# A change to a kernel

A Trainium2 kernel in raw Bass. Each change is traced through the code before it is run; then its result is given, and at the end why.

## The inputs

From the reference program:

~~~python
D_MODEL = 1024
BATCH = 1
SEQ = 256
DEPTH = 2
HEAD_DIM = 64
ROT_DIM = HEAD_DIM // 4
ROPE_THETA = 500000.0
NORM_EPS = 1e-6
Q_BLOCK = 128
D_FF = 2816
NEG_INF = -1e30
A_GROUPS = 4
A_CHUNK = 128
A_WIDTH = A_GROUPS * HEAD_DIM
B_HEADS = 12
B_KV_HEADS = 3
B_WIDTH = B_HEADS * HEAD_DIM
B_KV_WIDTH = B_KV_HEADS * HEAD_DIM
CMP_LEN = 32
CMP_STRIDE = 16
CMP_HIDDEN = 256
SLC_BLOCK = 64
SLC_TOPN = 8
WINDOW = 512
N_BRANCH = 3
FORCE_SCORE = 1e4
C_HEADS = 8
C_WIDTH = C_HEADS * HEAD_DIM
IDX_HEADS = 4
IDX_DIM = 32
IDX_ROT = IDX_DIM // 4
DSA_TOPK = 256
D_HEADS = 8
D_WIDTH = D_HEADS * HEAD_DIM
MOBA_BLOCK = 256
MOBA_TOPK = 3
EVEN_SPLITS = (2 * A_WIDTH, B_WIDTH) + (B_KV_WIDTH,) * 6 + (B_HEADS * N_BRANCH,)
ODD_SPLITS = (C_WIDTH, HEAD_DIM, HEAD_DIM, IDX_HEADS * IDX_DIM, IDX_DIM, IDX_HEADS, D_WIDTH, D_WIDTH, D_WIDTH)
EVEN_IN = sum(EVEN_SPLITS)
ODD_IN = sum(ODD_SPLITS)
MIX_OUT = A_WIDTH + B_WIDTH
N_EVEN = (DEPTH + 1) // 2
N_ODD = DEPTH // 2
DEPTH_2 = 1
def setup_inputs(seed=0):
    out = dict(first_inputs(seed))
    for name, value in second_inputs(seed + 1).items():
        if name != "x":
            out[name + "_2"] = value
    return out
def setup_inputs(seed=0):
    import zlib
    import numpy as np
    out = dict(_drawn_inputs(seed))
    spreads = {}
    factors = {'ev_cmp_pos_k': 4.312,
     'g_mix_2': 3.409,
     'w1_2': 3.445,
     'w2_2': 3.109,
     'a0_2': 3.999,
     'k_k_2': 62.1,
     'k_a_2': 2.902,
     'lnx_g_2': 58.16,
     'lnx_b_2': 40.218,
     'b_rgate_2': 34.49,
     'b_igate_2': 18.587,
     'g_ffn_2': 2.749,
     'b_rg_2': 6.04,
     'b_re_2': 27.786,
     'g_final_2': 28.014,
     'conv_b_2': 7.695,
     'b_ada_f_2': 3.105}
    for name, (base, spread) in spreads.items():
        noise = np.random.default_rng([zlib.crc32(name.encode()), seed]).standard_normal(out[name].shape)
        drawn = base * np.exp(spread * noise) if base else spread * noise
        out[name] = jnp.asarray(drawn.astype(out[name].dtype))
    for name, factor in factors.items():
        out[name] = (out[name] * factor).astype(out[name].dtype)
    return out
~~~

## The kernel

This version passes the check below. Parts that the changes do not touch are left out, as marked.

~~~python
from contextlib import ExitStack
import numpy as np
import concourse.bass as bass
from concourse import mybir
ALU = mybir.AluOpType
ACT = mybir.ActivationFunctionType
F32 = mybir.dt.float32
F32R = mybir.dt.float32r
I32 = mybir.dt.int32
U32 = mybir.dt.uint32
AX = mybir.AxisListType
P = 128
T = 256
D = 1024
# ... lines 15 to 20 left out
NAR = 29984
SRING = 5
N_EXP = 32
PASSES = N_EXP + 3
# ... lines 25 to 99 left out
class Line:
    def __init__(self, eng):
        self.eng, self.seen, self.count, self.last = eng, {}, {}, None
    def wait_ge(self, sem, value):
        if self.seen.get(id(sem), 0) < value:
            self.seen[id(sem)] = value
            self.eng.wait_ge(sem, value)
    def up(self, sem):
        self.count[id(sem)] = self.count.get(id(sem), 0) + 1
        self.last = (sem, self.count[id(sem)])
        return sem, 1
    def own(self):
        if self.last is not None:
# ... lines 113 to 120 stand in the diff
    slots = [i for i, k in enumerate(order) if k[0] in SPLIT_TAGS]
    place, before, user, cyc = [], [], {}, 0
    for i in slots:
        cyc = (cyc + 1) % SRING
        if order[i][0] == "win2" and cyc < 2:
            cyc = 2
        if order[i][0] == "wout2":
# ... lines 128 to 132 left out
def build(nc, W, S, K, XI, POS, OUT):
    with ExitStack() as ctx:
        def sb(name, shape, dt=F32):
            return ctx.enter_context(nc.sbuf_tensor(name, shape, dt))
        def signals(names):
            return [ctx.enter_context(nc.semaphore(n)) for n in names.split()]
# ... lines 139 to 143 left out
        with ExitStack() as c2:
            c2.enter_context(nc.sbuf_tensor("CGAP", [P, COFF["sgu_wT"][0]], F32))
# ... lines 146 to 148 left out
            c2.enter_context(nc.sbuf_tensor("KGAP", [P, NCOL + KOFF["madd0"][0] - COFF["sgu_wT"][0] - 4096 - 1024 - 512], F32))
# ... lines 150 to 152 left out
        SQ = sb("SQ", [P, 8, T])
        XT = sb("XT", [P, 8, T])
        RS = sb("RS", [P, T])
        pos = sb("pos", [P, 2], I32)
        small = sb("small", [P, 512])
        acc = sb("acc", [P, 2, 256])
        with ExitStack() as c2:
            AR = c2.enter_context(nc.sbuf_tensor("AR", [P, NAR], F32))
        with ExitStack() as c2:
            HH = c2.enter_context(nc.sbuf_tensor("HH", [P, 8, T], F32R))
            HL = c2.enter_context(nc.sbuf_tensor("HL", [P, 8, T], F32R))
# ... lines 164 to 166 left out
            c2.enter_context(nc.sbuf_tensor("WGAP", [P, NAR - 8192 - SRING * 4096], F32))
            WH = c2.enter_context(nc.sbuf_tensor("WH", [P, SRING, SLOT], F32R))
            WL = c2.enter_context(nc.sbuf_tensor("WL", [P, SRING, SLOT], F32R))
        with ExitStack() as c2:
            c2.enter_context(nc.sbuf_tensor("OGAP", [P, 5120], F32))
            OH = c2.enter_context(nc.sbuf_tensor("OH", [P, 8, T], F32R))
            OL = c2.enter_context(nc.sbuf_tensor("OL", [P, 8, T], F32R))
        with ExitStack() as c2:
            EH1 = c2.enter_context(nc.sbuf_tensor("EH1", [P, SLOT], F32R))
            EL1 = c2.enter_context(nc.sbuf_tensor("EL1", [P, SLOT], F32R))
            c2.enter_context(nc.sbuf_tensor("EGAP", [P, NAR - SRING * 4096 - 4096], F32))
            XS = c2.enter_context(nc.sbuf_tensor("XS", [P, 4, 2, 1024], F32R))
            EH0, EH2, EL2, EH3, EL3, EL0 = [c2.enter_context(nc.sbuf_tensor(n, [P, SLOT], F32R)) for n in ("EH0", "EH2", "EL2", "EH3", "EL3", "EL0")]
        with ExitStack() as c2:
            c2.enter_context(nc.sbuf_tensor("MGAP", [P, NAR - 640], F32))
            MK = c2.enter_context(nc.sbuf_tensor("MK", [P, 640], F32R))
        EH, EL = (EH0, EH1, EH2, EH3), (EL0, EL1, EL2, EL3)
        ps = ctx.enter_context(nc.psum_tensor("ps", [P, 8, 512], F32))
        d_pos, d_x, d_cons, d_cols, d_mats, d_out = signals("d_pos d_x d_cons d_cols d_mats d_out")
        d_ring = signals("d_ring0 d_ring1 d_ring2 d_ring3")
        (v_own,) = signals("v_own")
        a_wh, v_wl, p_raw = signals("a_wh v_wl p_raw")
        a_sq, p_ss, a_rms, v_xn, a_hh, v_hl, v_eps = signals("a_sq p_ss a_rms v_xn a_hh v_hl v_eps")
        v_sq, v_rs, v_gu = signals("v_sq v_rs v_gu")
        p_gu, a_silu, v_mul, a_ah, v_al, p_dn, p_res, v_x = signals("p_gu a_silu v_mul a_ah v_al p_dn p_res v_x")
        v_ada, p_ada, v_mod, a_tab, v_tab = signals("v_ada p_ada v_mod a_tab v_tab")
        p_pt, v_z, a_z, p_hT, a_hT, v_hT = signals("p_pt v_z a_z p_hT a_hT v_hT")
        a_mk, p_s, v_nm, a_e, p_t, a_pt, v_pt, p_o, v_o, v_fin = signals("a_mk p_s v_nm a_e p_t a_pt v_pt p_o v_o v_fin")
        p_ot, a_oh, v_ol, p_pr = signals("p_ot a_oh v_ol p_pr")
        g_kv, g_ms, p_kt, a_kt, v_kt, a_uv = signals("g_kv g_ms p_kt a_kt v_kt a_uv")
        a_hid, p_hid, p_kc, p_vb = signals("a_hid p_hid p_kc p_vb")
        p_sg, v_sg, a_gate, p_cs, v_cm, a_ce, v_cp = signals("p_sg v_sg a_gate p_cs v_cm a_ce v_cp")
        p_ct, a_ct, p_co, v_co = signals("p_ct a_ct p_co v_co")
        v_rope2, p_ix, v_ix = signals("v_rope2 p_ix v_ix")
        g_xb, p_w2, v_w2, a_w2, v_sh, v_cv = signals("g_xb p_w2 v_w2 a_w2 v_sh v_cv")
        p_gr, a_gr, v_mx, p_l1, a_l1, p_l2, a_l2 = signals("p_gr a_gr v_mx p_l1 a_l1 p_l2 a_l2")
        p_pp, p_tm, v_tm, a_tm, v_pb, p_gm, v_gm4, v_tt = signals("p_pp p_tm v_tm a_tm v_pb p_gm v_gm4 v_tt")
        p_n1, a_n1, p_n2, v_n2, a_av, a_wt, p_sa, v_sa, a_sa, v_un = signals("p_n1 a_n1 p_n2 v_n2 a_av a_wt p_sa v_sa a_sa v_un")
        a_gm, p_un, v_ya, v_mg, a_mh, v_ml = signals("a_gm p_un v_ya v_mg a_mh v_ml")
        v_yc, a_ys, v_yv, a_yr, v_yn, p_yt = signals("v_yc a_ys v_yv a_yr v_yn p_yt")
        v_wk, a_wk, p_wk = signals("v_wk a_wk p_wk")
# ... lines 208 to 213 stand in the diff
        def C(n, a=None, b=None):
            o, w = COFF[n]
            a, b = (0, w) if a is None else (a, b)
            return cols[:, o + a:o + b]
        def KC(n, a=None, b=None):
            o, w = KOFF[n]
            a, b = (0, w) if a is None else (a, b)
            return cons[:, o + a:o + b]
        ident = KC("ident")
        NC0 = COFF["sgu_wT"][0]
        MOD = small[:, 344:408]
        warm = small[:, 488:489]
        warm2 = small[:, 490:491]
        cs = small[:, 408:416]
        epsc = small[:, 489:490]
        gm = small[:, 416:440]
# ... lines 230 to 270 left out
        def act_split(act, q, *ns):
            for n in ns:
                i = split_slots[n]
                for c in range(4):
                    if c == 0:
                        q.wait_ge(*ring_at(i))
                        if split_before[n] is not None:
                            q.wait_ge(*place_read(split_before[n]))
                    act.activation(hi(n)[:, c * 512:c * 512 + 512], ring[:, i % RING, c * 512:c * 512 + 512], ACT.Copy).then_inc(*q.up(a_wh))
        def dve_split(v, q, *ns):
            for n in ns:
                i = split_slots[n]
                for c in range(4):
                    s = slice(c * 512, c * 512 + 512)
                    q.wait_ge(a_wh, 4 * n + c + 1)
                    ins = v.tensor_tensor(lo(n)[:, s], ring[:, i % RING, s], hi(n)[:, s].bitcast(F32), ALU.subtract)
                    if c == 3:
                        ins.then_inc(*q.up(v_wl))
        def mm3(pe, out, ah, al, bh, bl, start, stop, skip=False):
# ... lines 290 to 394 stand in the diff
            q.own()
        RC = small[:, 492:494]
        def pe_late_norm(pe, q, tag, columns=False):
            q.wait_ge(d_cons, 16)
            q.wait_ge(v_sq, 3 * LATE[tag] + 3)
            if columns:
                for th in range(2):
                    m = pe.matmul(ps[:, 7, th:th + 1], SQ[:, 0, th * 128:th * 128 + 128], KC("ones", 0, 1), start=True, stop=True)
            else:
                m = pe.matmul(ps[:, 7, 0:T], KC("ones"), SQ[:, 0, :], start=True, stop=True)
            m.then_inc(*q.up(p_ss))
        def act_late_norm(act, q, tag, x, gain, before=(), between=(), columns=False):
            n = LATE[tag]
            q.wait_ge(d_cols, 16)
            for i in range(4):
# ... lines 410 to 412 left out
                ins.then_inc(*q.up(a_hh))
            act_split(act, q, *before)
            for i in range(4):
                act.activation(SQ[:, 2 * i:2 * i + 2, :], XT[:, 2 * i:2 * i + 2, :], ACT.Square).then_inc(*q.up(a_sq))
            q.wait_ge(v_eps, 1)
            act.activation(warm, epsc, ACT.Sqrt)
            act_split(act, q, *between)
            q.wait_ge(p_ss, n + 1)
            if columns:
                act.activation(RC, ps[:, 7, 0:2], ACT.Sqrt, scale=1.0 / D, bias=epsc).then_inc(*q.up(a_rms))
            else:
                act.activation(RS[:, :], ps[:, 7, 0:T], ACT.Sqrt, scale=1.0 / D, bias=epsc).then_inc(*q.up(a_rms))
                act.activation(warm2, epsc, ACT.Silu)
        def dve_late_low(v, q, tag, gain, i):
            q.wait_ge(d_cols, 16)
            q.wait_ge(a_hh, 4 * SPLIT_NORM[tag] + i + 1)
# ... lines 429 to 431 left out
            ins.then_inc(*q.up(v_hl))
        def dve_late_norm(v, q, tag, before=(), between=(), columns=False):
            n = LATE[tag]
            dve_split(v, q, *before)
            q.wait_ge(a_sq, 4 * n + 4)
            for w in (4, 2, 1):
                q.own()
                v.tensor_tensor(SQ[:, 0:w, :], SQ[:, 0:w, :], SQ[:, w:2 * w, :], ALU.add).then_inc(*q.up(v_sq))
            dve_split(v, q, *between)
            q.wait_ge(a_rms, n + 1)
            r = RC if columns else RS[:, :]
            v.reciprocal(r, r).then_inc(*q.up(v_rs))
# ... lines 444 to 461 left out
        def pe_units(pe, q, tag, gu_bank, out_bank):
# ... lines 463 to 480 left out
            for u in range(n):
                g_at, u_at = at[(tag + "g", u)], at[(tag + "u", u)]
                for j in range(2):
# ... lines 484 to 491 left out
                    for k in range(8):
                        c = slice(k * 256 + j * 128, k * 256 + j * 128 + 128)
                        q.wait_ge(v_hl, 4 * SPLIT_NORM[tag] + k // 2 + 1)
# ... lines 495 to 507 left out
        def act_units(act, q, tag, extra=None):
            n, h0, d0 = 11, half0(tag), down0(tag)
            for i in range(2 * n):
# ... lines 511 to 513 left out
                act.activation(AF[:, si, 0, :], AF[:, si, 0, :], ACT.Silu).then_inc(*q.up(a_silu))
# ... lines 515 to 517 left out
                act.activation(AH[:, si, :], AF[:, si, 0, :], ACT.Copy).then_inc(*q.up(a_ah))
# ... lines 519 to 521 left out
        def dve_units(v, q, tag, extra=None):
            n, h0, d0 = 11, half0(tag), down0(tag)
            for i in range(2 * n):
# ... lines 525 to 529 left out
                v.tensor_tensor(AF[:, si], ps[:, b, :].rearrange("p (a t) -> p a t", a=2), RS[:, :].unsqueeze(1).broadcast_to([P, 2, T]), ALU.mult).then_inc(*q.up(v_gu))
# ... lines 531 to 533 left out
                v.tensor_tensor(AL[:, si, :], AF[:, si, 0, :], AH[:, si, :].bitcast(F32), ALU.subtract).then_inc(*q.up(v_al))
# ... lines 535 to 541 left out
        def dve_residual(v, q, tag, then=None):
            for b in range(5):
                if b < 4:
                    xv = XT[:, 2 * b:2 * b + 2, :].rearrange("p a t -> p (a t)")
                    q.wait_ge(p_res, res0(tag) + b + 1)
                    v.scalar_tensor_tensor(out=xv, in0=ps[:, b, :], scalar=0.5, in1=xv, op0=ALU.mult, op1=ALU.add).then_inc(*q.up(v_x))
                if b and then is not None:
                    dve_late_low(v, q, *then, b - 1)
# ... lines 550 to 560 left out
        def pe_ada(pe, q, g, bank):
            q.wait_ge(v_ada, g + 1)
            q.wait_ge(*bank)
            if g:
                q.wait_ge(v_mod, g)
# ... lines 566 to 568 left out
        def dve_mod(v, q, g):
            q.wait_ge(p_ada, g + 1)
            v.tensor_tensor(MOD[:, 2 * g:2 * g + 2], ps[:, 7, 0:2], C("b_ada", 2 * g, 2 * g + 2), ALU.add).then_inc(*q.up(v_mod))
# ... lines 572 to 576 left out
        def act_tables(act, q):
            q.wait_ge(d_cols, 16)
            act.activation(cs, C("c"), ACT.Silu).then_inc(*q.up(a_tab))
# ... lines 580 to 582 left out
        def dve_tables(v, q):
            q.wait_ge(d_pos, 16)
            q.wait_ge(d_cons, 16)
# ... lines 586 to 596 left out
            v.tensor_scalar(kk_, kk_, MAGIC, None, ALU.subtract).then_inc(*q.up(v_own))
# ... lines 598 to 612 left out
        def dve_softplus(v, q):
# ... lines 614 to 621 left out
            v.reciprocal(sp[:, 3], sp[:, 3]).then_inc(*q.up(v_own))
# ... lines 623 to 639 left out
        def act_softplus(act, q):
            q.wait_ge(v_tab, 2)
            act.activation(sp[:, 2], sp[:, 1], ACT.Exp, scale=-1.0).then_inc(*q.up(a_tab))
        TILES = {"evin": (0, "nm_0", 2468, (0, 1, 2, 3, 0, 1, 2, 3, 0, 1)), "odin": (10, "nm_1", 2340, (0, 1, 2, 3, 0, 1, 2, 3, 2, 7))}
        def pe_proj_tile(pe, q, tag, t):
# ... lines 645 to 647 left out
            for k in range(8):
                n = at[(tag, g, k // 4)]
                q.wait_ge(v_wl, n + 1)
                q.wait_ge(v_hl, 4 * SPLIT_NORM[norm] + k // 2 + 1)
# ... lines 652 to 667 left out
        def act_proj_tile(act, q, tag, t, Z):
# ... lines 669 to 673 left out
            act.activation(Z[:, 1, 512 * g:512 * g + w], ps[:, banks[t], 0:w], ACT.Copy, scale=RC[:, 1:2]).then_inc(*q.up(a_z))
# ... lines 675 to 711 left out
        def copy_heads(eng, q, dst, n, g0, banks, parity, rows=128):
            for i in range(0, n, 4):
# ... lines 714 to 721 left out
                else:
                    eng.activation(o, s, ACT.Copy).then_inc(*q.up(a_hT))
        def dve_rope(v, q, Z, c0, nh, hd, half, tmp, done):
# ... lines 725 to 741 left out
            v.tensor_tensor(x1, x1, t2, ALU.subtract).then_inc(*q.up(v_own))
# ... lines 743 to 746 left out
        def act_masks(act, q):
            act.activation(mkI, ident, ACT.Copy).then_inc(*q.up(a_mk))
            act.activation(mkC, KC("madd0"), ACT.Copy).then_inc(*q.up(a_mk))
# ... lines 750 to 803 left out
        def act_turn(act, q, items, i, i0, ch0, PT):
# ... lines 805 to 807 left out
            act.activation(PT[:, i % 2, 0:512], ps[:, 4, :], ACT.Copy).then_inc(*q.up(a_pt))
# ... lines 809 to 831 left out
        def dve_outs(v, q, items, i, i0, finish):
            q.wait_ge(a_e, i0 + i + 1)
            v.reciprocal(stats[:, i, 8:12], stats[:, i, 4:8]).then_inc(*q.up(v_own))
# ... lines 835 to 877 left out
        def act_proj_out(act, q, s):
            for n in range(4):
                oh, ol, x = o_parts(n)
                q.wait_ge(p_ot, 4 * s + n + 1)
                act.activation(oh, x, ACT.Copy).then_inc(*q.up(a_oh))
        def dve_proj_out(v, q, s):
            for n in range(4):
                oh, ol, x = o_parts(n)
                q.wait_ge(a_oh, 4 * s + n + 1)
                v.tensor_tensor(ol, x, oh.bitcast(F32), ALU.subtract).then_inc(*q.up(v_ol))
        def pe_proj_res(pe, q, tag, b0, done, bank, behind=None):
# ... lines 889 to 1538 left out
        def pe_proj_p(pe, q, tag, y, b0, bank):
            for g in range(2):
# ... lines 1541 to 1543 left out
                for j in range(4):
                    b = b0 + 2 * g + j // 2
                    if j % 2 == 0:
                        q.wait_ge(*bank(b))
# ... lines 1548 to 1705 left out
        def act_second(act, q):
            for n, (bn, dst) in enumerate((("b_r", GR), ("b_i", GI))):
                q.wait_ge(p_gr, n + 1)
                for c in range(4):
                    act.activation(dst[:, c, :], half_bank(2 * n, c), ACT.Sigmoid, bias=C(bn, c, c + 1)).then_inc(*q.up(a_gr))
            for n, (w1, w2, r, dst, mix) in enumerate(LORAS):
# ... lines 1712 to 1714 left out
                act.activation(lr[0:r, :], ps[0:r, 4, 0:T], (ACT.Tanh, ACT.Copy, ACT.Sigmoid)[n]).then_inc(*q.up(a_l1))
                q.wait_ge(p_l2, n + 1)
                for c in range(4):
                    if n < 2:
                        act.activation(dst[:, c, :], half_bank(5, c), ACT.Sigmoid, bias=C(("w0", "a0")[n], c, c + 1)).then_inc(*q.up(a_l2))
                    else:
                        act.activation(dst[:, c, :], half_bank(5, c), ACT.Copy).then_inc(*q.up(a_l2))
# ... lines 1722 to 1725 left out
            act.activation(A_, A_, ACT.Sqrt).then_inc(*q.up(a_wk))
            act.activation(GR, GR, ACT.Sqrt).then_inc(*q.up(a_wk))
            q.wait_ge(v_wk, 5)
            act.activation(d4, d4, ACT.Sqrt).then_inc(*q.up(a_wk))
# ... lines 1730 to 1734 left out
            act.activation(CU, CU, ACT.Exp, scale=-1.0).then_inc(*q.up(a_wk))
            q.wait_ge(p_raw, 6)
            act.activation(TN, ident.unsqueeze(1).broadcast_to([P, 16, 128]), ACT.Copy).then_inc(*q.up(a_wk))
            act.activation(TT2[1], ident.unsqueeze(1).broadcast_to([P, 8, 128]), ACT.Copy).then_inc(*q.up(a_wk))
            for s in range(4):
                q.wait_ge(p_gm, s // 2 * 2 + 2)
                act.activation(GM[:, 4 * s:4 * s + 4, 0:128], bank4(4 + s), ACT.Copy).then_inc(*q.up(a_gm))
            for n in range(16):
                c, j, r = n // 4, n // 2 % 2, n % 2
                q.wait_ge(p_gm, 4 + n + 1)
                act.activation(GM[:, mi(2 * c + r, j), 128:512], ps[:, 2 * r + j, 0:384], ACT.Copy).then_inc(*q.up(a_gm))
            for e in range(24):
                s = e % 4
                q.wait_ge(p_n1, e + 1)
                act.activation(XX[:, 4 * s:4 * s + 4, :], bank4(s), ACT.Copy).then_inc(*q.up(a_n1))
            q.wait_ge(p_wk, 3)
            for b in range(2):
                act.activation(AV[:, 8 * b:8 * b + 8, :], ps[:, 4 + 2 * b, :].rearrange("p (i v) -> p i v", i=8), ACT.Copy).then_inc(*q.up(a_av))
            act.activation(warm, epsc, ACT.Sqrt)
            q.wait_ge(p_wk, 4)
            act.activation(WT, bank4(3), ACT.Copy).then_inc(*q.up(a_wt))
            q.wait_ge(p_sa, 2)
            act.activation(SA[:, 1].rearrange("p (c r) v -> p c r v", r=2), ps[:, 1:3, 0:256].rearrange("p r (c v) -> p c r v", c=4), ACT.Copy).then_inc(*q.up(a_sa))
            for j in range(2):
                q.wait_ge(v_yc, j + 1)
                act.activation(YS[:, j, :], YC[:, j, :], ACT.Square).then_inc(*q.up(a_ys))
                q.wait_ge(v_yv, j + 1)
                act.activation(gst[:, 1, j, :], gst[:, 1, j, :], ACT.Sqrt).then_inc(*q.up(a_yr))
            for n in range(4):
                q.wait_ge(v_mg, n + 1)
                act.activation(OH[:, 2 * n:2 * n + 2, :], MG[:, 2 * n:2 * n + 2, :], ACT.Copy).then_inc(*q.up(a_mh))
        def dve_second(v, q):
# ... lines 1767 to 1774 left out
            v.tensor_tensor(DX[:, :, 1:T], SQ[:, :, 0:T - 1], SQ[:, :, 1:T], ALU.subtract).then_inc(*q.up(v_own))
            v.tensor_scalar(DX[:, :, 0:1], SQ[:, :, 0:1], -1.0, None, ALU.mult).then_inc(*q.up(v_own))
# ... lines 1777 to 1786 left out
            v.reciprocal(B_, B_).then_inc(*q.up(v_own))
# ... lines 1788 to 1823 left out
            v.reciprocal(d4, d4).then_inc(*q.up(v_own))
# ... lines 1825 to 1840 left out
            v.tensor_tensor(LW, CU, LW, ALU.subtract).then_inc(*q.up(v_wk))
# ... lines 1842 to 1859 left out
            v.tensor_copy(TT2[0], ident.unsqueeze(1).broadcast_to([P, 8, 128])).then_inc(*q.up(v_tt))
# ... lines 1861 to 1863 left out
            for s in range(4):
                q.wait_ge(p_gm, s // 2 * 2 + 1)
                v.copy_predicated(TN[:, 4 * s:4 * s + 4, :], KC("lv0").bitcast(U32).unsqueeze(1).broadcast_to([P, 4, 128]), bank4(s)).then_inc(*q.up(v_n2))
            for s in range(4):
                q.wait_ge(a_gm, s + 1)
                v.copy_predicated(TT4(s), KC("lt0").bitcast(U32).unsqueeze(1).broadcast_to([P, 4, 128]), GM[:, 4 * s:4 * s + 4, 0:128]).then_inc(*q.up(v_tt))
# ... lines 1870 to 1872 left out
            for n in range(1, 7):
# ... lines 1874 to 1881 left out
                if n < 5:
                    q.wait_ge(a_gm, 20)
                    v.copy_predicated(GM[:, 4 * n - 4:4 * n, 128:512], KC("gnot").bitcast(U32).unsqueeze(1).broadcast_to([P, 4, 384]),
                                      zcol.unsqueeze(2).broadcast_to([P, 4, 384])).then_inc(*q.up(v_gm4))
# ... lines 1886 to 1895 left out
            v.tensor_tensor(UT, ps[:, 6, 0:256].rearrange("p (c v) -> p c v", c=4), PPe.unsqueeze(2).broadcast_to([P, 4, 64]), ALU.mult).then_inc(*q.up(v_un))
# ... lines 1897 to 1911 left out
            def norm_var(j):
# ... lines 1913 to 1917 left out
                v.reciprocal(gst[:, 1, j, :], gst[:, 1, j, :]).then_inc(*q.up(v_own))
# ... lines 1919 to 1933 left out
            for n in range(4):
# ... lines 1935 to 1940 left out
                v.tensor_tensor(OL[:, c, :], MG[:, c, :], OH[:, c, :].bitcast(F32), ALU.subtract).then_inc(*q.up(v_ml))
# ... lines 1942 to 1996 left out
        def dve_shift(v, q):
            v.tensor_tensor(wsh, C("wre").rearrange("p (k n) -> p k n", k=8), shift2.unsqueeze(2).broadcast_to([P, 8, 36]), ALU.mult).then_inc(*q.up(v_lc))
# ... lines 1999 to 2007 left out
        def pe_pair(pe, q, p):
# ... lines 2009 to 2016 left out
            q.wait_ge(a_sq, 4 * NORM["moe"] + p + 1)
# ... lines 2018 to 2021 left out
            if p == 3:
                m.then_inc(*q.up(p_ss))
# ... lines 2024 to 2028 left out
        def act_pair(act, q, p):
            q.wait_ge(*xr("wout2")(p))
# ... lines 2031 to 2035 left out
            act.activation(SX.rearrange("p (k t) -> p k t", k=2), XT[:, 2 * p:2 * p + 2, :], ACT.Square).then_inc(*q.up(a_sq))
        def pe_routing(pe, q):
# ... lines 2038 to 2053 left out
            q.wait_ge(a_rms, NORM["moe"] + 1)
# ... lines 2055 to 2067 left out
        def pe_slots(pe, q):
# ... lines 2069 to 2072 left out
                for a in range(2):
                    m = pe.matmul(ps[:, 3, 32 * j:32 * j + 32], Gv[:, a, 128 * j:128 * j + 128].bitcast(F32), ELf[:, a, :], start=a == 0, stop=a == 1)
            m.then_inc(*q.up(p_mr))
            for j in range(4):
                for a in range(2):
                    m = pe.transpose(ps[:, 6 + j // 2, (j % 2) * 256 + a * 128:(j % 2) * 256 + a * 128 + 128], Gv[:, a, 128 * j:128 * j + 128].bitcast(F32), ident)
                if j % 2:
# ... lines 2080 to 2086 stand in the diff
                g, th = divmod(n, 2)
                q.wait_ge(p_xt, 2 * g + 2)
                act.activation(XK[:, 0, th, g * 512:g * 512 + 512].rearrange("p (b n) -> p b n", b=2), ps[:, 2 * g:2 * g + 2, th * 256:th * 256 + 256], ACT.Copy,
                               scale=RC[:, th:th + 1]).then_inc(*q.up(a_xh))
            q.wait_ge(p_mr, 2)
            act.activation(CB[0:32, :], ps[0:32, 6, 0:1].broadcast_to([32, 128]), ACT.Copy).then_inc(*q.up(a_mr))
            q.wait_ge(v_mr, 2)
            act.activation(eg, eg, ACT.Exp).then_inc(*q.up(a_mr))
            for k in range(8):
                if k == 4:
                    q.wait_ge(v_mr, 8)
                    act.activation(ELf, ELf, ACT.Exp).then_inc(*q.up(a_mr))
                    act.activation(warm3, KC("ones", 0, 1), ACT.Silu)
                q.wait_ge(p_xs, k + 1)
                act.activation(XSk[:, :, 0, k, :], ps[:, XS_BANKS[k], :].rearrange("p (j s) -> p j s", j=4), ACT.Identity, bias=shift2[:, k:k + 1]).then_inc(*q.up(a_xs))
            act_expert_split(act, q, 3)
        def dve_routing(v, q):
            b4 = st8[:, 0, :].unsqueeze(2).broadcast_to([P, 2, 4])
            q.wait_ge(a_rms, NORM["moe"] + 1)
            v.reciprocal(RC, RC).then_inc(*q.up(v_rs))
# ... lines 2107 to 2114 left out
            v.tensor_tensor(gsel, lg, b4, ALU.subtract).then_inc(*q.up(v_own))
            q.own()
            v.tensor_scalar(gsel, gsel, 0.0, None, ALU.is_ge).then_inc(*q.up(v_own))
            v.tensor_tensor(eg, lg, b4, ALU.subtract).then_inc(*q.up(v_mr))
# ... lines 2119 to 2123 left out
            v.tensor_scalar(gm1, gsel, 1.0, 1e30, ALU.subtract, ALU.mult).then_inc(*q.up(v_own))
            v.memset(EW, -3e38).then_inc(*q.up(v_own))
            q.own()
            v.tensor_tensor(EL_, le, gm1.unsqueeze(3).broadcast_to([P, 2, 4, 8]), ALU.add).then_inc(*q.up(v_own))
# ... lines 2128 to 2140 left out
            for n in range(4):
# ... lines 2142 to 2144 left out
                v.scalar_tensor_tensor(out=lo_, in0=ps[:, 2 * g:2 * g + 2, th * 256:th * 256 + 256], scalar=RC[:, th:th + 1], in1=hi_.bitcast(F32),
                                       op0=ALU.mult, op1=ALU.subtract).then_inc(*q.up(v_xl))
# ... lines 2147 to 2156 left out
            v.tensor_tensor(st8[:, 5, :], st8[:, 5, :], st8[:, 4, :], ALU.subtract).then_inc(*q.up(v_own))
# ... lines 2158 to 2169 left out
            v.tensor_tensor(ELf, ELf, M8[:, :, 0:1].broadcast_to([P, 2, 32]), ALU.subtract).then_inc(*q.up(v_own))
            q.own()
            v.tensor_scalar(ELf, ELf, -200.0, None, ALU.max).then_inc(*q.up(v_mr))
            def sorted_low(k):
                q.wait_ge(a_xs, k + 1)
                v.scalar_tensor_tensor(out=XSk[:, :, 1, k, :], in0=ps[:, XS_BANKS[k], :].rearrange("p (j s) -> p j s", j=4), scalar=shift2[:, k:k + 1],
                                       in1=XSk[:, :, 0, k, :].bitcast(F32), op0=ALU.add, op1=ALU.subtract).then_inc(*q.up(v_xs))
# ... lines 2177 to 2181 left out
            v.reciprocal(st8[:, 1, :], st8[:, 1, :]).then_inc(*q.up(v_own))
# ... lines 2183 to 2189 left out
            v.reciprocal(st8[:, 2, :], st8[:, 2, :]).then_inc(*q.up(v_own))
# ... lines 2191 to 2194 left out
            v.tensor_tensor(ELf, ELf, st8[:, 2, :].unsqueeze(2).broadcast_to([P, 2, 32]), ALU.mult).then_inc(*q.up(v_mr))
            sorted_low(7)
            dve_expert_split(v, q, 3)
        def dve_masks(v, q):
# ... lines 2199 to 2212 left out
            v.tensor_tensor(A2, blocks, first_.unsqueeze(1).broadcast_to([P, 4, 32]), ALU.is_equal).then_inc(*q.up(v_own))
# ... lines 2214 to 2218 left out
            v.tensor_tensor(S1, S1, experts.unsqueeze(1).broadcast_to([P, 3, 32]), ALU.mult).then_inc(*q.up(v_own))
# ... lines 2220 to 2237 left out
        def act_expert_split(act, q, n):
# ... lines 2239 to 2241 left out
            for c in range(2):
                s = slice(c * 1024, c * 1024 + 1024)
                act.activation(h[:, s], ring[:, i % RING, s], ACT.Copy).then_inc(*q.up(a_wh))
# ... lines 2245 to 2255 left out
        def pe_experts(pe, q):
            for u in range(PASSES + 1):
                for half in range(2):
# ... lines 2259 to 2283 left out
                    if u and half == 1:
# ... lines 2285 to 2289 left out
                        if i >= 2:
                            q.wait_ge(v_oa, i - 1)
# ... lines 2292 to 2296 left out
            q.wait_ge(a_ah, U0 + PASSES)
            q.wait_ge(v_mul, U0 + PASSES)
# ... lines 2299 to 2306 left out
        def act_experts(act, q):
            for u in range(PASSES + 2):
                i = u - 1
                if 0 <= i < PASSES:
# ... lines 2311 to 2313 left out
                    act.activation(HID[:, i % 2, :], ps[:, i % 2, 0:256], ACT.Silu).then_inc(*q.up(a_silu))
                if 1 <= u and u + 1 < PASSES:
                    act_expert_split(act, q, 2 * u + 3)
                if 0 <= i < PASSES:
# ... lines 2318 to 2320 left out
                    act.activation(acc[:, i % 2, :], ps[:, 2, (i % 2) * 256:(i % 2) * 256 + 256], ACT.Copy).then_inc(*q.up(a_ah))
                if u == 0:
                    for b in range(2):
                        q.wait_ge(p_mr, 6)
                        act.activation(GT[:, 512 * b:512 * b + 512], ps[:, 6 + b, :], ACT.Copy).then_inc(*q.up(a_mr))
                if u + 1 < N_EXP:
# ... lines 2327 to 2333 left out
                    act.activation(XW[:, w % 2, :], XS[:, bass.ds(j, 1), :, :].rearrange("p j h n -> p (j h n)"), ACT.Copy).then_inc(*q.up(a_xw))
                if u + 2 < PASSES:
                    act_expert_split(act, q, 2 * u + 4)
                if u >= PASSES - 2:
                    j = u - PASSES + 2
                    q.wait_ge(v_oa, N_EXP + j)
                    if j:
                        q.wait_ge(p_gu, U0 + 2 * (N_EXP - 1 + j) + 2)
                    act.activation(XS[:, j, 0, :], OA[:, j, :], ACT.Copy).then_inc(*q.up(a_os))
        def dve_add(v, q, i):
# ... lines 2344 to 2351 left out
            v.tensor_tensor(x, o, x, ALU.add).then_inc(*q.up(v_oa))
        def dve_experts(v, q):
            for u in range(PASSES + 2):
# ... lines 2355 to 2367 left out
                if u >= PASSES - 2:
                    j = u - PASSES + 2
                    q.wait_ge(a_os, j + 1)
                    v.tensor_tensor(XS[:, j, 1, :], OA[:, j, :], XS[:, j, 0, :].bitcast(F32), ALU.subtract).then_inc(*q.up(v_os))
# ... lines 2372 to 2392 left out
        def xr(tag):
            return lambda i: (v_x, XRES[tag] + i + 1)
# ... lines 2395 to 2399 left out
        def tensor_program(pe):
            q = Line(pe)
            pe_units(pe, q, "f1_0", none, none)
            q.wait_ge(v_mod, 2)
# ... lines 2404 to 2407 left out
            pe_units(pe, q, "f2_0", lambda b: [xr("evout")(b - 4)], lambda b: [(v_ol, b + 1)])
            q.wait_ge(v_mod, 12)
            pe_units(pe, q, "f1_1", lambda b: [(v_mul, 44)], lambda b: [xr("f2_0")(b)])
            q.wait_ge(v_mod, 22)
            pe_proj_tok(pe, q, "odin", lambda b: [xr("f1_1")(b)], pe_odd_early(pe, q), 8)
            pe_odd(pe, q)
            pe_proj_out(pe, q, 1, oO, (v_o, 20))
            pe_proj_res(pe, q, "odout", 4, (v_ol, 8), lambda b: [{4: (a_pt, 20), 5: (v_pt, 10)}.get(b, (v_o, 20))])
            pe_units(pe, q, "f2_1", lambda b: [xr("odout")(b - 4)], lambda b: [(v_ol, 4 + b + 1)])
            pe_two_norms(pe, q)
            pe_win2(pe, q)
            pe_second(pe, q)
            pe_shift(pe, q)
# ... lines 2421 to 2427 stand in the diff
            act.dma_start(pos[:, :], POS).then_inc(d_pos, 16)
            act.dma_start(cons[:, :], K).then_inc(d_cons, 16)
            act_late_norm(act, q, "f1_0", lambda i: (d_x, 16), C("n1_0"), before=(0, 1), between=(2,))
            act_split(act, q, 3, 4)
            act_units(act, q, "f1_0", act_tables)
            act_late_norm(act, q, "nm_0", xr("f1_0"), C("nm_0"), between=tail("f1_0"), columns=True)
            act_proj_tok(act, q, "evin", eZ, act_even_early(act, q), 5)
            act_even(act, q)
            q.wait_ge(v_fin, 6)
            act_split(act, q, 43)
            act_proj_out(act, q, 0)
            act_split(act, q, 44, 45, 46, 47, 48, 49)
            act_late_norm(act, q, "f2_0", xr("evout"), C("n2_0"))
            act_units(act, q, "f2_0")
            act_late_norm(act, q, "f1_1", xr("f2_0"), C("n1_1"), between=tail("f2_0"))
            act_units(act, q, "f1_1", act_softplus)
            act_late_norm(act, q, "nm_1", xr("f1_1"), C("nm_1"), between=tail("f1_1"), columns=True)
            act_proj_tok(act, q, "odin", oZ, act_odd_early(act, q), 4)
            act_odd(act, q)
            q.wait_ge(v_o, 20)
            act_split(act, q, 123)
            act_proj_out(act, q, 1)
# ... lines 2450 to 2456 stand in the diff
            q.wait_ge(v_ml, 4)
            act_split(act, q, 178, 179, 180, 181)
            for p in range(4):
                if p < 3:
                    act_expert_split(act, q, p)
# ... lines 2462 to 2468 stand in the diff
            for i in range(4):
                dve_late_low(v, q, "f1_0", C("n1_0"), i)
            dve_late_norm(v, q, "f1_0", before=(0, 1), between=(2,))
            dve_split(v, q, 3, 4)
            dve_units(v, q, "f1_0", dve_tables)
            dve_residual(v, q, "f1_0", ("nm_0", C("nm_0")))
            dve_late_norm(v, q, "nm_0", between=tail("f1_0"), columns=True)
# ... lines 2476 to 2478 left out
            dve_split(v, q, 43)
            dve_proj_out(v, q, 0)
            dve_split(v, q, 44, 45, 46, 47)
# ... lines 2482 to 2490 left out
            dve_units(v, q, "f1_1", dve_softplus)
            dve_residual(v, q, "f1_1", ("nm_1", C("nm_1")))
            dve_late_norm(v, q, "nm_1", between=tail("f1_1"), columns=True)
# ... lines 2494 to 2496 left out
            dve_split(v, q, 123)
            dve_proj_out(v, q, 1)
            dve_split(v, q, 124, 125, 126, 127)
            for g in range(4):
                if g < 2:
                    dve_split(v, q, 128 + g)
                dve_proj_add(v, q, "odout", g)
# ... lines 2504 to 2514 stand in the diff
            dve_win2(v, q)
            dve_second(v, q)
            dve_split(v, q, 178, 179, 180, 181)
            dve_shift_row(v, q)
            dve_expert_split(v, q, 0)
            dve_proj_add(v, q, "wout2", 0)
            dve_expert_split(v, q, 1)
            dve_proj_add(v, q, "wout2", 1)
            dve_expert_split(v, q, 2)
            dve_proj_add(v, q, "wout2", 2)
            dve_proj_add(v, q, "wout2", 3)
            dve_routing(v, q)
            dve_experts(v, q)
            for c in range(8):
                q.wait_ge(p_res, 16 + c // 2 + 1)
# ... lines 2530 to 2536 stand in the diff
            q.wait_ge(v_x, 24)
            pool.memset(XB[:, :, 0:3], 0.0).then_inc(*q.up(g_xb))
            pool_tables(pool, q)
        def sync_program(sp_):
            q = Line(sp_)
            sp_.dma_start(XT[:, :, :], XI).then_inc(d_x, 16)
            for n in range(order.index(("moea", 0))):
                if n >= RING:
                    q.wait_ge(*slot_read(n - RING))
                sp_.dma_start(ring[:, n % RING, :], W[n]).then_inc(d_ring[n % RING], 16)
                if n == 3 * RING:
# ... lines 2548 to 2554 stand in the diff
        block.tensor(tensor_program)
        block.scalar(scalar_program)
        block.vector(vector_program)
        block.gpsimd(gpsimd_program)
        block.sync(sync_program)
def pack_weights(i):
# ... lines 2561 to 2674 left out
~~~

## The check

Each version is built for the chip and then run in the instruction-level simulator with its race detector on. The run must end, and the outputs must be finite and agree with the reference within bounds. A version can fail by a data race, a semaphore race, a deadlock, NaN or inf, wrong values, a read of memory that it has not written, or a refusal by the build. The simulator fills memory that was never written with NaN and refuses most reads of bytes that still belong to an earlier tile.

## Change 1, to the kernel above

~~~diff
--- before.py
+++ after.py
@@ -113,8 +113,7 @@
             self.wait_ge(*self.last)
 FFNS = ("f1_0", "f2_0", "f1_1", "f2_1")
 LATE = {"f1_0": 0, "nm_0": 1, "f2_0": 2, "f1_1": 3, "nm_1": 4, "f2_1": 5}
-NORMED = {"mix2": 0, "final": 1}
-NORM = {"f1_0": 0, "nm_0": 1, "f2_0": 2, "f1_1": 3, "nm_1": 4, "f2_1": 5, "mix2": 7, "moe": 8, "final": 9}
+NORM = {"f1_0": 0, "nm_0": 1, "f2_0": 2, "f1_1": 3, "nm_1": 4, "f2_1": 5, "mix2": 6, "moe": 8, "final": 9}
 SPLIT_NORM = {"f1_0": 0, "nm_0": 1, "f2_0": 2, "f1_1": 3, "nm_1": 4, "f2_1": 5, "mix2": 6}
 XRES = {"f1_0": 0, "evout": 4, "f2_0": 8, "f1_1": 12, "odout": 16, "f2_1": 20, "wout2": 24, "moe": 28}
 def split_tables(order):
@@ -208,6 +207,7 @@
         (v_ev,) = signals("v_ev")
         p_mr, v_mr, a_mr, g_mr = signals("p_mr v_mr a_mr g_mr")
         a_xg, v_lc, p_lc = signals("a_xg v_lc p_lc")
+        p_row, a_sh = signals("p_row a_sh")
         p_xt, a_xh, v_xl, p_xs, a_xs, v_xs, a_xw = signals("p_xt a_xh v_xl p_xs a_xs v_xs a_xw")
         p_th, v_oa, a_os, v_os = signals("p_th v_oa a_os v_os")
         d_md = signals("d_md0 d_md1")
@@ -290,105 +290,116 @@
             pe.matmul(out, ah, bh, start=start, stop=False, skip_group_check=skip)
             pe.matmul(out, ah, bl, start=False, stop=False, skip_group_check=skip)
             return pe.matmul(out, al, bh, start=False, stop=stop, skip_group_check=skip)
-        def pe_norm(pe, q, tag, bank):
-            n = NORM[tag]
-            q.wait_ge(*bank)
+        TMP = AR[:, 2048:4096].rearrange("p (k t) -> p k t", k=8)
+        DG = AR[:, 6144:6656].rearrange("p (n t) -> p n t", n=4)
+        g12 = small[:, 494:502]
+        on2 = small[:, 472:488].rearrange("p (k n) -> p k n", k=8)
+        r1, r2 = small[:, 502:504], small[:, 504:506]
+        def pe_row(pe, q, n, bank):
+            for th in range(2):
+                m = pe.matmul(ps[:, bank, th * 128:th * 128 + 128], KC("ones"), DG[:, n + th, :], start=True, stop=True)
+            m.then_inc(*q.up(p_row))
+        def dve_diag(v, q, n, r):
+            v.tensor_tensor(DG[:, n:n + 2, :], ident.unsqueeze(1).broadcast_to([P, 2, 128]), r.unsqueeze(2).broadcast_to([P, 2, 128]), ALU.mult).then_inc(*q.up(v_sq))
+        def pe_two_norms(pe, q):
+            q.wait_ge(v_mod, 32)
+            q.wait_ge(v_sq, 20)
             for k in range(8):
-                q.wait_ge(a_sq, 4 * n + k // 2 + 1)
-                m = pe.matmul(ps[:, 7, 0:T], KC("ones"), SQ[:, k, :], start=k == 0, stop=k == 7)
+                q.wait_ge(a_sq, 24 + k // 2 + 1)
+                for th in range(2):
+                    m = pe.matmul(ps[:, 6 + th, 0:2], SQ[:, k, th * 128:(th + 1) * 128], on2[:, k, :], start=k == 0, stop=k == 7)
             m.then_inc(*q.up(p_ss))
-        def act_norm(act, q, tag, x, between=(), nextf=ACT.Silu):
-            n = NORM[tag]
+            q.wait_ge(v_sq, 22)
+            pe_row(pe, q, 0, 5)
+            q.wait_ge(v_sq, 23)
+            pe_row(pe, q, 2, 4)
+        def act_two_norms(act, q, x, shift):
+            act.activation(warm, epsc, ACT.Sqrt)
             for i in range(4):
                 q.wait_ge(*x(i))
                 act.activation(SQ[:, 2 * i:2 * i + 2, :], XT[:, 2 * i:2 * i + 2, :], ACT.Square).then_inc(*q.up(a_sq))
-            q.wait_ge(d_cons, 16)
-            act.activation(warm, KC("ones", 0, 1), ACT.Sqrt)
-            act_split(act, q, *between)
-            q.wait_ge(p_ss, n + 1)
-            q.wait_ge(v_eps, 1)
-            if NORMED[tag]:
-                q.wait_ge(v_xn, 4 * NORMED[tag])
-            act.activation(RS[:, :], ps[:, 7, 0:T], ACT.Sqrt, scale=1.0 / D, bias=epsc).then_inc(*q.up(a_rms))
-            act.activation(warm2, KC("ones", 0, 1), nextf)
-            if tag in SPLIT_NORM:
-                for i in range(4):
-                    q.wait_ge(v_xn, 4 * NORMED[tag] + i + 1)
-                    act.activation(HH[:, 2 * i:2 * i + 2, :], SQ[:, 2 * i:2 * i + 2, :], ACT.Copy).then_inc(*q.up(a_hh))
-        def dve_norm(v, q, tag, gain, shift=None, out=None, between=()):
-            n = NORM[tag]
-            out = SQ if out is None else out
-            dve_split(v, q, *between)
-            q.wait_ge(d_cols, 16)
-            q.wait_ge(a_rms, n + 1)
-            v.reciprocal(RS[:, :], RS[:, :]).then_inc(*q.up(v_own))
+            q.wait_ge(p_ss, 7)
+            act.activation(r1, ps[:, 6:8, 0:1].rearrange("p b n -> p (b n)"), ACT.Sqrt, scale=1.0 / D, bias=epsc).then_inc(*q.up(a_rms))
+            q.wait_ge(v_sq, 20)
+            for i in range(4):
+                for k in (2 * i, 2 * i + 1):
+                    ins = act.activation(TMP[:, k, :], XT[:, k, :], ACT.Copy, scale=g12[:, k:k + 1])
+                ins.then_inc(*q.up(a_sq))
+                if i == 0:
+                    q.wait_ge(v_sq, 21)
+                    act.activation(r2, r2, ACT.Sqrt, scale=1.0 / D, bias=epsc).then_inc(*q.up(a_rms))
+            for i in range(4):
+                q.wait_ge(v_xn, i + 1)
+                for k in (2 * i, 2 * i + 1):
+                    ins = act.activation(SQ[:, k, :], SQ[:, k, :], ACT.Identity, bias=shift[:, k:k + 1])
+                ins.then_inc(*q.up(a_sh))
+                q.wait_ge(a_sh, i + 1)
+                act.activation(HH[:, 2 * i:2 * i + 2, :], SQ[:, 2 * i:2 * i + 2, :], ACT.Copy).then_inc(*q.up(a_hh))
+        def dve_two_gains(v, q, gain):
+            v.memset(on2[:, :, 0:1], 1.0).then_inc(*q.up(v_sq))
+            v.tensor_tensor(g12, gain, C("nf"), ALU.mult).then_inc(*q.up(v_own))
+            v.tensor_tensor(on2[:, :, 1:2], C("nf").unsqueeze(2), C("nf").unsqueeze(2), ALU.mult).then_inc(*q.up(v_sq))
+        def dve_two_norms(v, q):
+            q.wait_ge(a_rms, 7)
+            v.reciprocal(r1, r1).then_inc(*q.up(v_own))
+            q.own()
+            v.tensor_tensor(r2, r1, r1, ALU.mult).then_inc(*q.up(v_own))
+            q.own()
+            v.tensor_tensor(r2, r2, ps[:, 6:8, 1:2].rearrange("p b n -> p (b n)"), ALU.mult).then_inc(*q.up(v_sq))
+            q.wait_ge(a_rms, 8)
+            v.reciprocal(r2, r2).then_inc(*q.up(v_own))
+            q.own()
+            v.tensor_tensor(r2, r2, r1, ALU.mult).then_inc(*q.up(v_own))
+            q.own()
+            dve_diag(v, q, 0, r2)
+            dve_diag(v, q, 2, r1)
             for i in range(5):
                 if i < 4:
-                    q.own() if i == 0 else None
-                    for k in (2 * i, 2 * i + 1):
-                        ins = v.scalar_tensor_tensor(out=out[:, k, :], in0=XT[:, k, :], scalar=gain[:, k:k + 1], in1=RS[:, :], op0=ALU.mult, op1=ALU.mult)
-                        if shift is not None:
-                            ins.then_inc(*q.up(v_own))
-                            q.own()
-                            ins = v.tensor_scalar(out[:, k, :], out[:, k, :], shift[:, k:k + 1], None, ALU.add)
-                    ins.then_inc(*q.up(v_xn))
-                if i and tag in SPLIT_NORM:
-                    j = 2 * i - 2
-                    q.wait_ge(a_hh, 4 * SPLIT_NORM[tag] + i)
-                    v.tensor_tensor(HL[:, j:j + 2, :], SQ[:, j:j + 2, :], HH[:, j:j + 2, :].bitcast(F32), ALU.subtract).then_inc(*q.up(v_hl))
-        S2 = AR[:, 0:2048].rearrange("p (k t) -> p k t", k=8)
-        R2 = AR[:, 6144:6400]
-        g12 = small[:, 494:502]
-        def pe_two_norms(pe, q):
-            q.wait_ge(v_mod, 32)
-            for k in range(8):
-                q.wait_ge(a_sq, 24 + 2 * (k // 2) + 1)
-                m = pe.matmul(ps[:, 7, 0:T], KC("ones"), SQ[:, k, :], start=k == 0, stop=k == 7)
-                if k == 7:
-                    m.then_inc(*q.up(p_ss))
-                q.wait_ge(a_sq, 24 + 2 * (k // 2) + 2)
-                m = pe.matmul(ps[:, 6, 0:T], KC("ones"), S2[:, k, :], start=k == 0, stop=k == 7)
-            m.then_inc(*q.up(p_ss))
-        def act_two_norms(act, q, x):
-            for i in range(4):
-                q.wait_ge(*x(i))
-                act.activation(SQ[:, 2 * i:2 * i + 2, :], XT[:, 2 * i:2 * i + 2, :], ACT.Square).then_inc(*q.up(a_sq))
-                for k in (2 * i, 2 * i + 1):
-                    ins = act.activation(S2[:, k, :], XT[:, k, :], ACT.Square, scale=C("nf", k, k + 1))
-                ins.then_inc(*q.up(a_sq))
-            act.activation(warm, epsc, ACT.Sqrt)
-            q.wait_ge(p_ss, 7)
-            act.activation(RS[:, :], ps[:, 7, 0:T], ACT.Sqrt, scale=1.0 / D, bias=epsc).then_inc(*q.up(a_rms))
-            q.wait_ge(v_sq, 20)
-            act.activation(R2, R2, ACT.Sqrt, scale=1.0 / D, bias=epsc).then_inc(*q.up(a_rms))
-            for i in range(4):
-                q.wait_ge(v_xn, i + 1)
-                act.activation(HH[:, 2 * i:2 * i + 2, :], SQ[:, 2 * i:2 * i + 2, :], ACT.Copy).then_inc(*q.up(a_hh))
-        def dve_two_norms(v, q, gain, shift):
-            v.tensor_tensor(g12, gain, C("nf"), ALU.mult).then_inc(*q.up(v_own))
-            q.wait_ge(a_rms, 7)
-            v.reciprocal(RS[:, :], RS[:, :]).then_inc(*q.up(v_own))
-            q.own()
-            v.tensor_tensor(R2, RS[:, :], RS[:, :], ALU.mult).then_inc(*q.up(v_sq))
-            q.own()
-            q.wait_ge(p_ss, 8)
-            v.tensor_tensor(R2, R2, ps[:, 6, 0:T], ALU.mult).then_inc(*q.up(v_sq))
-            q.wait_ge(a_rms, 8)
-            v.reciprocal(R2, R2).then_inc(*q.up(v_own))
-            q.own()
-            v.tensor_tensor(R2, R2, RS[:, :], ALU.mult).then_inc(*q.up(v_own))
-            q.own()
-            for i in range(5):
-                if i < 4:
-                    for k in (2 * i, 2 * i + 1):
-                        v.scalar_tensor_tensor(out=SQ[:, k, :], in0=XT[:, k, :], scalar=g12[:, k:k + 1], in1=R2, op0=ALU.mult, op1=ALU.mult).then_inc(*q.up(v_own))
-                        q.own()
-                        ins = v.tensor_scalar(SQ[:, k, :], SQ[:, k, :], shift[:, k:k + 1], None, ALU.add)
-                    ins.then_inc(*q.up(v_xn))
+                    q.wait_ge(a_sq, 28 + i + 1)
+                    q.wait_ge(p_row, 1)
+                    v.tensor_tensor(SQ[:, 2 * i:2 * i + 2, :], TMP[:, 2 * i:2 * i + 2, :], ps[:, 5, 0:T].unsqueeze(1).broadcast_to([P, 2, T]), ALU.mult).then_inc(*q.up(v_xn))
                 if i:
                     j = 2 * i - 2
                     q.wait_ge(a_hh, 4 * SPLIT_NORM["mix2"] + i)
                     v.tensor_tensor(HL[:, j:j + 2, :], SQ[:, j:j + 2, :], HH[:, j:j + 2, :].bitcast(F32), ALU.subtract).then_inc(*q.up(v_hl))
+            q.wait_ge(p_row, 2)
+            v.tensor_copy(RS[:, :], ps[:, 4, 0:T]).then_inc(*q.up(v_own))
+            q.own()
+        def pe_last_norm(pe, q):
+            q.wait_ge(v_oa, PASSES)
+            for k in range(8):
+                q.wait_ge(a_sq, 36 + k // 2 + 1)
+                for th in range(2):
+                    m = pe.matmul(ps[:, 6 + th, 0:1], SQ[:, k, th * 128:(th + 1) * 128], KC("ones", 0, 1), start=k == 0, stop=k == 7)
+            m.then_inc(*q.up(p_ss))
+            q.wait_ge(v_sq, 24)
+            pe_row(pe, q, 0, 5)
+        def act_last_norm(act, q, x, gain, shift):
+            act.activation(warm, epsc, ACT.Sqrt)
+            for i in range(4):
+                q.wait_ge(*x(i))
+                act.activation(SQ[:, 2 * i:2 * i + 2, :], XT[:, 2 * i:2 * i + 2, :], ACT.Square).then_inc(*q.up(a_sq))
+            q.wait_ge(p_ss, 9)
+            act.activation(r1, ps[:, 6:8, 0:1].rearrange("p b n -> p (b n)"), ACT.Sqrt, scale=1.0 / D, bias=epsc).then_inc(*q.up(a_rms))
+            for i in range(4):
+                for k in (2 * i, 2 * i + 1):
+                    ins = act.activation(SQ[:, k, :], XT[:, k, :], ACT.Copy, scale=gain[:, k:k + 1])
+                ins.then_inc(*q.up(a_sq))
+            for i in range(4):
+                q.wait_ge(v_xn, 4 + i + 1)
+                for k in (2 * i, 2 * i + 1):
+                    ins = act.activation(SQ[:, k, :], SQ[:, k, :], ACT.Identity, bias=shift[:, k:k + 1])
+                ins.then_inc(*q.up(a_sh))
+        def dve_last_norm(v, q):
+            q.wait_ge(a_rms, 10)
+            v.reciprocal(r1, r1).then_inc(*q.up(v_own))
+            q.own()
+            dve_diag(v, q, 0, r1)
+            for i in range(4):
+                q.wait_ge(a_sq, 40 + i + 1)
+                q.wait_ge(p_row, 3)
+                x = SQ[:, 2 * i:2 * i + 2, :]
+                v.tensor_tensor(x, x, ps[:, 5, 0:T].unsqueeze(1).broadcast_to([P, 2, T]), ALU.mult).then_inc(*q.up(v_xn))
         def dve_first_norm(v, q):
             for k in range(8):
                 v.scalar_tensor_tensor(out=XT[:, k, :], in0=XT[:, k, :], scalar=C("nf", k, k + 1), in1=RS[:, :], op0=ALU.mult, op1=ALU.mult).then_inc(*q.up(v_own))
@@ -2080,7 +2091,7 @@
                     m.then_inc(*q.up(p_mr))
         def act_routing(act, q):
             act.activation(warm, epsc, ACT.Sqrt)
-            q.wait_ge(p_ss, NORM["moe"] + 1)
+            q.wait_ge(p_ss, 8)
             act.activation(RC, ps[:, 6:8, 0:1].rearrange("p b n -> p (b n)"), ACT.Sqrt, scale=1.0 / D, bias=epsc).then_inc(*q.up(a_rms))
             q.wait_ge(v_rs, 7)
             for n in range(4):
@@ -2421,7 +2432,7 @@
             pe_proj_res(pe, q, "wout2", 0, (v_ml, 4), lambda b: [(v_ya, 2)], pe_pair)
             pe_routing(pe, q)
             pe_experts(pe, q)
-            pe_norm(pe, q, "final", (v_oa, PASSES))
+            pe_last_norm(pe, q)
         def scalar_program(act):
             q = Line(act)
             act.dma_start(cols[:, 0:NC0], S[:, 0:NC0]).then_inc(d_cols, 16)
@@ -2450,7 +2461,7 @@
             act_split(act, q, 124, 125, 126, 127, 128, 129)
             act_late_norm(act, q, "f2_1", xr("odout"), C("n2_1"))
             act_units(act, q, "f2_1")
-            act_two_norms(act, q, xr("f2_1"))
+            act_two_norms(act, q, xr("f2_1"), MOD[:, 0:8])
             act_split(act, q, 161, 162)
             act_win2(act, q)
             act_second(act, q)
@@ -2462,7 +2473,7 @@
                 act_pair(act, q, p)
             act_routing(act, q)
             act_experts(act, q)
-            act_norm(act, q, "final", xr("moe"))
+            act_last_norm(act, q, xr("moe"), gm[:, 16:24], MOD[:, 48:56])
         def vector_program(v):
             q = Line(v)
             v.memset(epsc, 1e-6).then_inc(*q.up(v_eps))
@@ -2504,11 +2515,12 @@
                 dve_late_low(v, q, "f2_1", C("n2_1"), g)
             dve_late_norm(v, q, "f2_1")
             dve_units(v, q, "f2_1")
-            dve_residual(v, q, "f2_1")
             for n, (gn, o) in enumerate((("g_mix", 8), ("g_ffn", 32), ("g_final", 56))):
                 v.scalar_tensor_tensor(out=gm[:, 8 * n:8 * n + 8], in0=MOD[:, o:o + 8], scalar=1.0, in1=C(gn), op0=ALU.add, op1=ALU.mult).then_inc(*q.up(v_own))
             q.own()
-            dve_two_norms(v, q, gm[:, 0:8], MOD[:, 0:8])
+            dve_two_gains(v, q, gm[:, 0:8])
+            dve_residual(v, q, "f2_1")
+            dve_two_norms(v, q)
             dve_split(v, q, 161, 162)
             dve_first_norm(v, q)
             dve_shift(v, q)
@@ -2530,7 +2542,7 @@
                 ins = v.scalar_tensor_tensor(out=XT[:, c, :], in0=half_bank(0, c), scalar=MOD[:, 40 + c:41 + c], in1=XT[:, c, :], op0=ALU.mult, op1=ALU.add)
                 if c % 2:
                     ins.then_inc(*q.up(v_x))
-            dve_norm(v, q, "final", gm[:, 16:24], MOD[:, 48:56])
+            dve_last_norm(v, q)
         def gpsimd_program(pool):
             q = Line(pool)
             pool_even(pool, q)
@@ -2548,7 +2560,7 @@
                     sp_.dma_start(cols[:, NC0:NCOL], S[:, NC0:NCOL]).then_inc(d_mats, 16)
             sync_experts(sp_, q)
             for n in range(4):
-                q.wait_ge(v_xn, 4 * NORMED["final"] + n + 1)
+                q.wait_ge(a_sh, 4 + n + 1)
                 sp_.dma_start(OUT[:, 2 * n:2 * n + 2, :], SQ[:, 2 * n:2 * n + 2, :]).then_inc(d_out, 16)
             q.wait_ge(d_out, 64)
         block = ctx.enter_context(nc.Block())
~~~

### Trace

1. Hunks in order.
- Tables: `NORMED` is dropped and `NORM["mix2"]` goes from 7 to 6.
- Signals: `p_row` and `a_sh` are added.
- Norms: `pe_norm`, `act_norm` and `dve_norm` go. The two-norm functions are rewritten with `TMP` (AR 2048:4096), `DG` (AR 6144:6656), `on2` (small 472:488), `g12`, and `r1`, `r2` (small 502:506). They use PSUM banks 4 to 7. `*_last_norm` is new.
- `act_routing`: the `p_ss` wait becomes 8.
- Programs: new calls on PE, ACT and DVE. The gains move ahead of `dve_residual(v, q, "f2_1")`.
- Sync: the output wait moves from `v_xn` to `a_sh`.

2. `v_sq` values. Six late norms give three increments each, so 18. `dve_two_gains` gives 19 (memset) and 20 (nf squared). `dve_two_norms` gives 21 (r2 product), 22 and 23 (diagonals). `dve_last_norm` gives 24. The waits are 20, 21, 22, 23 and 24, each on the intended producer.

3. `a_sq` values. Late norms reach 24. The squares are 25 to 28 and PE waits for `24 + k // 2 + 1`: k=0 needs 25, k=7 needs 28. `TMP` gives 29 to 32, and DVE waits for `28 + i + 1`. The routing pairs use `4 * NORM["moe"] + p + 1`, so 33 to 36, which still fits. The last norm gives 37 to 40 and 41 to 44, matching waits on 36 and 40 plus an index.

4. `p_ss` and `a_rms`. `p_ss`: late 6, two norms now 7 only, pair 3 gives 8, last gives 9. The waits are 7, 8 and 9. `a_rms`: 6, then r1 is 7, r2 is 8, routing is 9, last is 10. `dve_routing` waits for `NORM["moe"] + 1` = 9 and `dve_last_norm` for 10. These agree.

5. Remaining counters. `v_xn` is 1 to 4, then 5 to 8, with ACT waiting for `i + 1` and `4 + i + 1`. `a_sh` is 1 to 4, then 5 to 8, and sync waits for `4 + n + 1`. `p_row` is 1, 2 and 3. Each semaphore here has one producing engine.

6. Can the engines wait in a circle? ACT writes r1 (7), waits for `v_sq` 20, which DVE gave before the residual, writes TMP block 0, then waits for 21. DVE reaches 21 from `a_rms` 7 alone. ACT gives `a_rms` 8, DVE gives 22 and 23, and PE gives `p_row` 1 and 2. DVE then multiplies, ACT shifts on `v_xn`, and DVE subtracts on `a_hh`. There is no cycle. The last norm is the same chain with fewer links.

7. Arithmetic. The column matmul gives, per token on the partition, sum x² in column 0 and sum nf²x² in column 1. r1 = 1/sqrt(sum x²/D + eps). r2 starts as r1² times column 1, then takes the same square root and reciprocal, then `ALU.mult` by r1. That is the product of both norms. `ones.T @ diag(r)` puts r[q] in column q on every partition, with th choosing the 128-column half. `TMP` holds x·nf·gain, so SQ = TMP·row + shift is the former value. RS gets the r1 row, which `dve_first_norm` needs.

8. Does `TMP` collide with `HL`? AR and HH are opened at the same place, so HH is 0:2048 and HL is 2048:4096, exactly `TMP`. HL block j is written after `a_hh` of that block, which follows the shift, which follows `v_xn` from the DVE read of TMP block j. ACT's last TMP write precedes its first HH copy. The earlier PE readers of HL precede `p_res`, and ACT's writes follow `v_x`. The overlap is ordered.

9. SQ reuse. DVE overwrites the squares only after `a_rms` 7, hence after `p_ss` 7. ACT's in-place shift waits for `v_xn`, and its HH copy waits for `q.wait_ge(a_sh, i + 1)`, a wait on its own shift. The HL subtraction and later DVE reads follow `a_hh`. In the last norm ACT's gain copy over SQ waits for `p_ss` 9; DVE waits for `a_sq` and `p_row` 3; sync reads after `a_sh`. Closed by those lines.

10. PSUM. Banks 6 and 7 each hold one accumulation group, so the interleaved `start` flags do not meet; the Trainium skill puts the clearing at one bank per quadrant. `pe_row` puts two finished products in disjoint columns of one bank, so the second start clears bits but no data. DVE reads bank 5 while PE may write bank 4, and those are different banks. ACT reads 6:8 before `a_rms` 7, and DVE reads them after it.

11. Among the earlier users of banks 4 to 7 at the two norms, DVE reads of gate and up results precede `v_x`, and bank 7's products for `MOD` are closed by `q.wait_ge(v_mod, 32)`. At the end `q.wait_ge(v_oa, PASSES)` covers the expert sums, and `a_sq` 37 to 40 follow the residual additions.

12. Bank 4 afterwards: `v.tensor_copy(RS[:, :], ps[:, 4, 0:T])` comes after the last `v_hl`, so `v_hl` alone does not hold win2 off bank 4. DVE's splits 161 and 162 come later in its queue, so tiles from 161 on are held by `v_wl`. Which bank an earlier win2 tile takes stands in left-out lines, so this stays open.

13. The moved gains. `gm` reads MOD right after `dve_units`, without the residual's `p_res` waits between. Whether the final `dve_mod` is followed by a wait that covers it lies in omitted lines of `dve_units`. The unit loop's ACT round trips cover any that is not in the very last trip. The `q.own()` after `gm` covers `gm` before `g12`, and ACT reads g12 after `v_sq` 20, a later DVE instruction.

14. Space. `on2`, `r1` and `r2` lie inside `small` (512 wide, last index 505). Names such as `shift2` and `st8` are placed in left-out lines, so a clash there cannot be judged. `DG` adds 6400:6656 to bytes once used by R2. Its writes follow all feed-forward readers, and at the end all expert readers. The place of XB, which gpsimd clears after `v_x` 24, is not printed.

15. Operand rules. Each DVE instruction has at most one PSUM tensor. `Copy` with a column scale and `Identity` with a column bias both take [P, 1] operands, as ACTIVATE allows. Matmul operands are fp32 in SBUF, outputs are within one bank, and gpsimd touches no PSUM.

16. Weighing: every printed count, value and ordering closes. The riskiest new access is the bank 4 read into RS, held off from win2 tiles 161 on by the `v_wl` order; after it, the moved `gm` read of MOD. Neither is shown to fail. The forecast is a pass, with a data race as the remaining danger.

Verdict before the run: it passes the check (chance of passing: 77 in 100).

### Result

The version passed the check. It also gave the right result on a Trainium2 chip.

## Why change 1 passed

A near version failed with a data race:

~~~text
PsumBankConflict: PSUM bank conflict (core 0): DVE READ(ps) and the earlier PE WRITE(ps) both use PSUM bank 5, partitions 0-31, and nothing orders them: the earlier instruction is PE instruction #7854 and engine DVE is only synchronized with PE instructions through #7852.
Prior Instruction I-8496 :  PE Matmult out=[dt.float32@ps_set+2944:[[4096, 128], [1, 128]]] in=[dt.float32@AR_set+6528:[[29984, 128], [1, 128]], dt.float32@cons_set+128:[[3396, 128], [1, 128]]] start_tensor_calc=True stop_tensor_calc=True tile_size=(128, 128) tile_position=(0, 0)  update:S[p_row]++1
[cut]
~~~

From that version to this one:

~~~diff
--- before.py
+++ after.py
@@ -296,7 +296,7 @@
         on2 = small[:, 472:488].rearrange("p (k n) -> p k n", k=8)
         r1, r2 = small[:, 502:504], small[:, 504:506]
-        def pe_row(pe, q, n, o):
+        def pe_row(pe, q, n, bank):
             for th in range(2):
-                m = pe.matmul(ps[:, 5, o + th * 128:o + th * 128 + 128], KC("ones"), DG[:, n + th, :], start=True, stop=True)
+                m = pe.matmul(ps[:, bank, th * 128:th * 128 + 128], KC("ones"), DG[:, n + th, :], start=True, stop=True)
             m.then_inc(*q.up(p_row))
         def dve_diag(v, q, n, r):
@@ -311,7 +311,7 @@
             m.then_inc(*q.up(p_ss))
             q.wait_ge(v_sq, 22)
-            pe_row(pe, q, 0, 0)
+            pe_row(pe, q, 0, 5)
             q.wait_ge(v_sq, 23)
-            pe_row(pe, q, 2, 256)
+            pe_row(pe, q, 2, 4)
         def act_two_norms(act, q, x, shift):
             act.activation(warm, epsc, ACT.Sqrt)
@@ -364,5 +364,5 @@
                     v.tensor_tensor(HL[:, j:j + 2, :], SQ[:, j:j + 2, :], HH[:, j:j + 2, :].bitcast(F32), ALU.subtract).then_inc(*q.up(v_hl))
             q.wait_ge(p_row, 2)
-            v.tensor_copy(RS[:, :], ps[:, 5, T:2 * T]).then_inc(*q.up(v_own))
+            v.tensor_copy(RS[:, :], ps[:, 4, 0:T]).then_inc(*q.up(v_own))
             q.own()
         def pe_last_norm(pe, q):
@@ -374,5 +374,5 @@
             m.then_inc(*q.up(p_ss))
             q.wait_ge(v_sq, 24)
-            pe_row(pe, q, 0, 0)
+            pe_row(pe, q, 0, 5)
         def act_last_norm(act, q, x, gain, shift):
             act.activation(warm, epsc, ACT.Sqrt)
~~~

The riskiest spot is the pair of row products in `pe_two_norms`. DVE multiplies by `ps[:, 5, 0:T]` after `q.wait_ge(p_row, 1)`, while PE, needing only `q.wait_ge(v_sq, 23)`, goes on to the second product. Nothing makes that product wait for those reads. `pe_row(pe, q, 2, 4)` keeps it right: the second row lands in bank 4, and DVE reads it there after `q.wait_ge(p_row, 2)`.

The near version put both rows in bank 5, with `pe_row(pe, q, 2, 256)`. Its message names a PE write at `ps_set+2944`: 5 × 512 + 384, column 256 + 128 of bank 5. The operand `AR_set+6528` is 6144 + 3 × 128, so `DG[:, 3, :]`, the second half of the second row. DVE was synchronized with PE only through #7852, likely the matmul giving `p_row` 1; the write is #7854. The DVE read is likely the first multiply by bank 5.

The columns were disjoint, but the PSUM page of the Trainium skill counts a collision by bank and 32-partition quadrant, not by address, and the message applies that rule. By that page a chip would raise `PSUM_COLLISION` if the two met in time; the near version on a chip is not run.

The trace in hindsight. The forecast was right. Step 10 decided it: "DVE reads bank 5 while PE may write bank 4, and those are different banks" is exactly what the near version broke.

Step 16 ranked other places as riskiest, the bank 4 read into `RS` and the moved `gm` read, and gave the bank split no weight.

Steps 11 to 14 rested partly on left-out lines: earlier bank users, the win2 banks, the last `dve_mod`, the names in `small`, the place of XB. The pass shows that the check met no fault there in the simulator; the chip run shows a right result, not that every order is enforced. Which unseen line protects each stays unknown.

To carry over. When one engine writes two results in turn, another starts reading the first on a count that precedes the second, and nothing makes the second wait for those reads, check that the two lie in different PSUM banks or 32-partition quadrants, since disjoint columns of one bank and quadrant still conflict.
